# A change to a kernel

A Trainium2 kernel in Tile for eight cores. Each change is traced through the code before it is run; then its result is given, and at the end why.

## The inputs

From the reference program:

~~~python
D_MODEL = 1024
BATCH = 1
SEQ = 512
DEPTH = 2
MIX_WIDTH = D_MODEL
A_HEADS = 6
A_QK_DIM = 32
A_V_DIM = 2 * A_QK_DIM
A_WIDTH = A_HEADS * A_V_DIM
POOL_WINDOWS = (2, 4, 8, 16)
POOL_GROUP_DIM = 64
POOL_GROUPS = len(POOL_WINDOWS)
POOL_WIDTH = POOL_GROUPS * POOL_GROUP_DIM
C_HEADS = 6
C_KV_GROUPS = 2
C_HEADS_PER_GROUP = C_HEADS // C_KV_GROUPS
C_HEAD_DIM = 64
C_WIDTH = C_HEADS * C_HEAD_DIM
C_KV_WIDTH = C_KV_GROUPS * C_HEAD_DIM
CMP_BLOCK = 32
CMP_STRIDE = 16
SEL_BLOCK = 64
N_SEL = 16
WINDOW = 512
N_BRANCH = 3
FORCED_SCORE = 1.0e4
D_FF = 4 * D_MODEL
ROPE_THETA = 10000.0
LN_EPS = 1e-5
RMS_EPS = 1e-6
ALPHA = (2 * DEPTH) ** 0.25
BETA = (8 * DEPTH) ** -0.25
Q_BLOCK = 128
NSA_Q_BLOCK = 64
N_IN = sum(IN_SPLITS)
kernel_name = "hymba_diffattn_pool_nsa_deepnorm"
_drawn_inputs = setup_float32
def setup_float32(seed: int = 0) -> dict:
    key = jax.random.key(0)
    ks = jax.random.split(key, 22)
    def nrm(k, shape, s):
        return jax.random.normal(k, shape, jnp.float32) * s
    return {
        'x': nrm(ks[0], (BATCH, SEQ, D_MODEL), 1.0),
        'w_in': nrm(ks[1], (DEPTH, D_MODEL, N_IN), D_MODEL ** -0.5),
        'lam_q1': nrm(ks[2], (DEPTH, A_QK_DIM), 0.1),
        'lam_k1': nrm(ks[3], (DEPTH, A_QK_DIM), 0.1),
        'lam_q2': nrm(ks[4], (DEPTH, A_QK_DIM), 0.1),
        'lam_k2': nrm(ks[5], (DEPTH, A_QK_DIM), 0.1),
        'subln_g': 1.0 + nrm(ks[6], (DEPTH, A_V_DIM), 0.02),
        'w_pool': nrm(ks[7], (DEPTH, POOL_GROUPS, POOL_GROUP_DIM, POOL_GROUP_DIM), POOL_GROUP_DIM ** -0.5),
        'pool_scale': 1.0 + nrm(ks[8], (DEPTH, POOL_WIDTH), 0.1),
        'cmp_pe_k': nrm(ks[9], (DEPTH, CMP_BLOCK, C_HEAD_DIM), 0.1),
        'cmp_pe_v': nrm(ks[10], (DEPTH, CMP_BLOCK, C_HEAD_DIM), 0.1),
        'w_cmp_k': nrm(ks[11], (DEPTH, CMP_BLOCK, C_HEAD_DIM, C_HEAD_DIM), (CMP_BLOCK * C_HEAD_DIM) ** -0.5),
        'w_cmp_v': nrm(ks[12], (DEPTH, CMP_BLOCK, C_HEAD_DIM, C_HEAD_DIM), (CMP_BLOCK * C_HEAD_DIM) ** -0.5),
        'w_out': nrm(ks[13], (DEPTH, MIX_WIDTH, D_MODEL), BETA * MIX_WIDTH ** -0.5),
        'ln1_g': 1.0 + nrm(ks[14], (DEPTH, D_MODEL), 0.02),
        'ln1_b': nrm(ks[15], (DEPTH, D_MODEL), 0.02),
        'w_up': nrm(ks[16], (DEPTH, D_MODEL, D_FF), D_MODEL ** -0.5),
        'w_down': nrm(ks[17], (DEPTH, D_FF, D_MODEL), BETA * D_FF ** -0.5),
        'ln2_g': 1.0 + nrm(ks[18], (DEPTH, D_MODEL), 0.02),
        'ln2_b': nrm(ks[19], (DEPTH, D_MODEL), 0.02),
    }
def setup_float32(seed=0):
    import zlib
    import numpy as np
    out = dict(_drawn_inputs(seed))
    spreads = {}
    factors = {'lam_q1': 2.785,
     'lam_k1': 3.65,
     'lam_q2': 4.552,
     'subln_g': 8.0,
     'pool_scale': 2.735,
     'cmp_pe_k': 8.0,
     'cmp_pe_v': 3.469}
    for name, (base, spread) in spreads.items():
        noise = np.random.default_rng([zlib.crc32(name.encode()), seed]).standard_normal(out[name].shape)
        drawn = base * np.exp(spread * noise) if base else spread * noise
        out[name] = __import__('jax').numpy.asarray(drawn.astype(out[name].dtype))
    for name, factor in factors.items():
        out[name] = (out[name] * factor).astype(out[name].dtype)
    return out
def setup_inputs():
    return {k: jnp.asarray(v).astype(jnp.bfloat16) for k, v in setup_float32(0).items()}
~~~

## The kernel

This version passes the check below. Parts that the changes do not touch are left out, as marked.

~~~python
import math
import ml_dtypes
import numpy as np
from concourse import mybir
import concourse.bass as bass
BF = mybir.dt.bfloat16
F32 = mybir.dt.float32
AF = mybir.ActivationFunctionType
OP = mybir.AluOpType
AX = mybir.AxisListType
T = 512
D = 1024
DEPTH = 2
ALPHA = (2 * DEPTH) ** 0.25
LN_EPS = 1e-5
RMS_EPS = 1e-6
NEG = -1e30
BIG = 3.0e38
GROUPS = [list(range(8))]
def input_shard_spec():
    eight = ("core_a", "core_b", "hbm")
    return {
        "w_up": (None, None, eight),
        "w_down": (None, eight, None),
    }
class InOrder:
    def __init__(self, tc, eng):
        self._tc, self._eng = tc, eng
    def __getattr__(self, name):
        fn = getattr(self._eng, name)
        def call(*a, **k):
            ins = fn(*a, **k)
            self._tc.keep_in_program_order(ins)
            return ins
        return call
class Packer:
    def __init__(self):
        self.parts, self.off, self.w = [], {}, 0
    def add(self, name, arr):
        arr = np.asarray(arr, np.float32)
        arr = arr.reshape(arr.shape[0], arr.shape[1], -1) if arr.ndim > 2 else arr
        self.off[name] = (self.w, arr.shape[-1])
        self.parts.append(arr)
        self.w += arr.shape[-1]
    def array(self):
        return np.concatenate(self.parts, axis=-1)
def per_core_tables():
# ... lines 48 to 52 left out
    def tab(dim):
        inv = 1.0 / (10000.0 ** (np.arange(0, dim, 2, dtype=np.float64) / dim))
        ang = tq * inv[None, None, :]
        return np.cos(ang), np.sin(ang)
# ... lines 57 to 67 left out
        def tabh(dim):
            ang = th * (1.0 / (10000.0 ** (np.arange(0, dim, 2, dtype=np.float64) / dim)))[None, None, :]
            return np.cos(ang), np.sin(ang)
# ... lines 71 to 79 left out
    def mask(tqq, n):
        tk = (8 * np.arange(n)[None, :] + r).reshape(1, 1, 8 * n)
        return np.where(tk <= tqq, 0.0, NEG)
# ... lines 83 to 92 left out
    M = np.zeros((8, 128, 4, 4, 64), np.float32)
# ... lines 94 to 106 left out
def const_tables():
    pk = Packer()
    p = np.arange(128)
    pk.add("ident", np.eye(128, dtype=np.float32))
    pk.add("mA", (p[:, None] // 32 == np.arange(4)[None, :]).astype(np.float32))
    hh, qq = p // 64, p % 32
# ... lines 113 to 121 left out
def kernel(tc, ins, outs):
    nc = tc.nc
    out = outs[0]
    V, A, G, PE, SP = (InOrder(tc, e) for e in (nc.vector, nc.scalar, nc.gpsimd, nc.tensor, nc.sync))
# ... lines 126 to 132 left out
    with tc.sbuf_pool(name="sb", bufs=1) as sb, tc.sbuf_pool(name="wk", bufs=1) as wk, \
            tc.psum_pool(name="ps", bufs=1) as psp:
        cnt = [0]
        def S(shape, dt=BF, name=None):
            return sb.tile(shape, dt, name=name)
        BUFS = {"hs": 3, "ht": 3, "hu": 3, "KTh": 2, "gh": 2, "hr": 2, "xT": 2, "zb": 4, "xh": 2, "hid": 2, "part": 2, "lnt": 2, "lnst": 2, "lnjk": 2, "lnms": 2, "lnnv": 2, "lnrs": 2, "lny": 2,
                "sq": 2, "rst": 2, "Pt": 7, "PTC": 4, "PTA": 4, "Dg": 5, "rq": 4, "sm": 4, "rcp": 4}
        def W(shape, dt=BF, tag="w"):
            cnt[0] += 1
            return wk.tile(shape, dt, name=f"{tag}{cnt[0]}", tag=tag, bufs=BUFS.get(tag, 1))
        def P(nm, tag="S", dt=F32):
            cnt[0] += 1
            return psp.tile([128, 512 if dt == F32 else 1024], dt, name=f"P{nm}_{cnt[0]}", tag=f"b{tag}", bufs={"S": 3, "T": 3, "O": 2}[tag])
        ct = S([128, cb.shape[1]], name="ct")
        A.dma_start(out=ct[:], in_=cb_d[:, :])
        wdn = [S([128, 4, 1024], name="wdn")] * 2
        xs = wdn[0]
# ... lines 150 to 165 left out
        def side_loads():
            for l in range(DEPTH):
                A.dma_start(out=wg[:, l], in_=ins["w_in"][l].rearrange("(k p) c -> p k c", p=128)[:, :, 2560:2578])
            for k, nm in enumerate(("ln1_g", "ln1_b", "ln2_g", "ln2_b")):
                A.dma_start(out=lnv[:, k], in_=ins[nm][:, :].rearrange("l (n c) -> n l c", n=4))
        pct = S([128, pcb.shape[2]], name="pct")
        def C(name):
            o, w = co[name]
            return ct[:, o:o + w]
        def PC(name):
            o, w = pco[name]
            return pct[:, o:o + w]
        ident = C("ident")
        lamt = S([128, 4, 2, 32], name="lamt")
        prow = S([16, 64], name="prow")
        qrow = S([16, 128], name="qrow")
        wc = S([128, 2, 2, 4, 64], name="wc")
        invc = S([128, 2, 64], F32, name="invc")
# ... lines 184 to 186 left out
        lamc = S([128, 2], F32, name="lamc")
        G.memset(qrow[:], 0.0)
        def small_loads():
            SP.dma_start(out=pct[:], in_=pc_d[bass.ds(pid, 1)].rearrange("o p f -> (o p) f"))
            for kv, (pn, wn) in enumerate((("cmp_pe_k", "w_cmp_k"), ("cmp_pe_v", "w_cmp_v"))):
                wsrc = ins[wn][:, :, :, :].rearrange("l (a c) d e -> c d (l a) e", c=8)
                psrc = ins[pn][:, :, :].rearrange("l (a c) d -> c (l a) d", c=8)
                SP.dma_start(out=wc[0:64, kv].rearrange("p l a e -> p (l a) e"), in_=wsrc[bass.ds(pid, 1)].rearrange("o d a e -> (o d) a e"))
                SP.dma_start(out=prow[8 * kv:8 * kv + 8, :], in_=psrc[bass.ds(pid, 1)].rearrange("o a d -> (o a) d"))
        def param_loads():
            SP.dma_start(out=qrow[0:2, 0:64], in_=ins["subln_g"][:, :])
            SP.dma_start(out=qrow[2:6, :], in_=ins["pool_scale"][:, :].rearrange("l (a p) -> (l a) p", p=128))
            for k, nm in enumerate(("lam_q1", "lam_k1", "lam_q2", "lam_k2")):
                SP.dma_start(out=lamt[:, k].rearrange("p a b -> p (a b)"), in_=ins[nm][:, :].flatten().partition_broadcast(128))
        def more_loads():
            for l in range(DEPTH):
                for gp in range(2):
                    SP.dma_start(out=wpool[64 * gp:64 * gp + 64, l], in_=ins["w_pool"][l].rearrange("(a g) c d -> g c a d", g=2)[gp])
            SP.dma_start(out=pairM[:], in_=pair_d[:, :])
            SP.dma_start(out=invc[:].rearrange("p a b -> p (a b)"), in_=inv_d[bass.ds(pid, 1)].rearrange("o p f -> (o p) f"))
# ... lines 207 to 211 left out
        def gated(cell, o_ap, i_ap, gate):
            G.tensor_copy(cell, gate)
            SP.dma_start(out=o_ap, in_=i_ap)
        def load_wout(l, gate, *parts):
            w = ins["w_out"][l]
            for part in parts:
                if part < 2:
                    k0, k1 = ((0, 2), (2, 5))[part]
                    gated(wout[l][0:1, k0, 0:1], wout[l][:, k0:k1, :], w[128 * k0:128 * k1, :].rearrange("(k p) c -> p k c", p=128), gate)
                else:
                    for g in range(2):
                        r0 = 640 + 192 * g
                        gated(wout[l][64 * g:64 * g + 1, 5, 0:1], wout[l][64 * g:64 * g + 64, 5:8, :], w[r0:r0 + 192, :].rearrange("(j e) c -> e j c", e=64), gate)
        def load_ffn(l, gate, which=("up", "down")):
            for kk in range(2 if "up" in which else 0):
                gated(wup[l][0:1, 4 * kk, 0:1], wup[l][:, 4 * kk:4 * kk + 4], ins["w_up"][l].rearrange("(k p) c -> p k c", p=128)[:, 4 * kk:4 * kk + 4], gate)
            for kk in range(2 if "down" in which else 0):
                gated(wdn[l][0:1, 2 * kk, 0:1], wdn[l][:, 2 * kk:2 * kk + 2], ins["w_down"][l].rearrange("(k p) c -> p k c", p=128)[:, 2 * kk:2 * kk + 2], gate)
        def load_win1(gate, *pieces):
            src = ins["w_in"][1].rearrange("(k p) c -> p k c", p=128)
            for h, a, b in pieces:
                gated(w1[0:1, h, 0, a:a + 1], w1[:, h, :, a:b], src[:, :, 1280 * h + a:1280 * h + b], gate)
        VS = [S([128, 512], name=f"VS{l}") for l in range(DEPTH)]
        t1k = S([128, 384], name="t1k")
        t2k = S([128, 384], name="t2k")
        qC = S([128, 3, 2, 2, 32], name="qC")
        kcp = S([128, 2, 32], BF, name="kcp")
        epsl = S([128, 2], F32, name="epsl")
        V.memset(epsl[:, 0:1], LN_EPS)
# ... lines 241 to 245 left out
        PJ = S([128, 8, 160], name="PJ")
        KT = S([128, 8, 5, 64], name="KT")
        VL = S([128, 4, 512], name="VL")
        VH = S([128, 4, 384], name="VH")
        KC = S([128, 8, 64], BF, name="KC")
        XA = S([128, 8, 8, 64], name="XA")
        XF = [S([128, 8, 8, 32], name=f"XF{H}") for H in range(2)]
        RC = [S([128, 2, 1024], name=f"RC{H}") for H in range(2)]
        FIN = [t[:].rearrange("p r k i -> p r (k i)") for t in XF]
        shared = [t[:] for t in (PJ, KT, VL, VH, KC, *XF, *RC)]
        def transpose_x(zb, dst):
            pt = P("pt", "T", BF)
            for j in range(4):
                PE.transpose(pt[:, 128 * j:128 * j + 128], zb[:, 128 * j:128 * j + 128], ident)
            V.tensor_copy(dst[:].rearrange("p (n j) i -> p j n i", n=2), pt[:, 0:512].rearrange("p (j n i) -> p j n i", j=4, n=2))
        def keep_warm(n, src, tag="T"):
            wb = P("wb", tag)
            for _ in range(n):
                PE.matmul(wb[:], lhsT=src[:, 0:128], rhs=src, start=True, stop=True)
        def flat(t):
            return t[:].rearrange("p k i -> p (k i)")
        xT = W([128, 8, 64], tag="xT")
        small_loads()
        for j in range(4):
            keep_warm(1 - j // 2, ct[:, 0:512])
            for kh in range(2):
                pt = P("pt", "TTOTTOTO"[2 * j + kh], BF)
                for kk in range(4):
                    k = 4 * kh + kk
                    PE.transpose(pt[:, 128 * kk:128 * kk + 128], xs[:, j, 128 * k:128 * k + 128], ident)
                (V.tensor_copy if kh == 0 else A.copy)(XA[:, :, 4 * kh:4 * kh + 4, 16 * j:16 * j + 16].rearrange("p r k i -> p k r i"),
                                                       pt[:, 0:512].rearrange("p (k i r) -> p k r i", k=4, r=8))
# ... lines 278 to 281 left out
            def v4(ap, h):
                return ap.rearrange("p b (h e) -> p b h e", e=h)
# ... lines 284 to 289 left out
        class Norm:
            def __init__(self, acc, res, l, which):
                self.acc, self.res = acc, res
                self.g, self.b = lnp[:, l, 2 * which, :], lnp[:, l, 2 * which + 1, :]
            def s0(self):
                self.t = W([128, 256], F32, tag="lnt")
                self.st = W([128, 2], F32, tag="lnst")
                V.scalar_tensor_tensor(self.t[:], self.res, ALPHA, self.acc, OP.mult, OP.add, accum_out=self.st[:, 0:1])
                jk = W([128, 256], BF, tag="lnjk")
                A.activation(jk[:], self.t[:], AF.Square, accum_out=self.st[:, 1:2])
            def s1(self):
                self.pm = P("pm", "T")
                PE.matmul(self.pm[:, 0:2], lhsT=pairM[:], rhs=self.st[:], start=True, stop=True)
# ... lines 303 to 310 left out
            def s3(self):
                self.y = W([128, 256], BF, tag="lny")
                V.scalar_tensor_tensor(self.y[:], self.t[:], self.ms[:], self.g, OP.subtract, OP.mult)
            def s4(self):
                self.zb = W([128, 256], BF, tag="zb")
                V.scalar_tensor_tensor(self.zb[:], self.y[:], self.rs[:], self.b, OP.mult, OP.add)
                return self.zb[:]
            def s5(self, dst):
                pt = P("pt", "T", BF)
                for j in range(2):
                    PE.transpose(pt[:, 128 * j:128 * j + 128], self.zb[:, 128 * j:128 * j + 128], ident)
                V.tensor_copy(dst.rearrange("p (n j) i -> p j n i", n=4), pt[:, 0:256].rearrange("p (j n i) -> p j n i", j=2, n=4))
        with tc.collective(replica_groups=GROUPS, shared_outs=shared, sems=32) as cc:
            sem = iter(cc.sems)
            def send(*parts):
                s = next(sem)
                inc, dsts = 0, []
                for dst, src, pat in parts:
                    inc += cc.remote_dma_broadcast_einops(dst, src, remote_sem=s, **pat)
                    dsts.append(dst)
                cc.wait_inc(s, inc, acquire=dsts)
# ... lines 332 to 339 left out
            def gate_exp(pg):
                ge = W([128, 9], F32, tag="ge")
                V.tensor_scalar(ge[:], pg[:, 0:9], -1.0, 80.0, OP.mult, OP.min)
                A.activation(ge[:], ge[:], AF.Exp)
                return ge
            def gate_rec(ge):
                V.tensor_scalar(ge[:], ge[:], 1.0, None, OP.add)
                gates = W([128, 3, 3], F32, tag="gates")
                V.reciprocal(gates[:].rearrange("p j r -> p (j r)"), ge[:])
                V.tensor_tensor(gates[:, :, 0], gates[:, :, 0], PC("okr").to_broadcast([128, 3]), OP.mult)
                gb = W([128, 3, 3], tag="gateb")
                V.tensor_copy(gb[:].rearrange("p j r -> p (j r)"), gates[:].rearrange("p j r -> p (j r)"))
                return gates, gb
            def gate_c(gb):
                pgc = P("pgc", "T")
                for br in range(2):
                    for h in range(2):
                        PE.matmul(pgc[64 * br:64 * br + 64, 3 * h:3 * h + 3], lhsT=ident[:, 64 * h:64 * h + 64], rhs=gb[:, :, 1 + br], start=(h == 0), stop=(h == 1))
                gateC = W([128, 2, 3], F32, tag="gateC")
                V.tensor_copy(gateC[:].rearrange("p h j -> p (h j)"), pgc[:, 0:6])
                return gateC
            pjs = W([128, 8, 160], tag="pjs")
            pjb = [P("pj") for _ in range(3)]
            for n in range(2):
                for r in range(8):
                    b, o = r // 3, 160 * (r % 3)
                    for k in range(4 * n, 4 * n + 4):
                        for h in range(2):
                            PE.matmul(pjb[b][64 * h:64 * h + 64, o:o + 160], lhsT=XA[:, r, k, :], rhs=wT0[:, h, k, :],
                                      start=(r % 3 == 0 and k == 0), stop=(r in (2, 5, 7) and k == 7))
                    if n == 1 and r in (2, 5, 7):
                        dst = pjs[:, 3 * b:r + 1, :].rearrange("p r c -> p (r c)")
                        (A.copy if b != 1 else V.tensor_copy)(dst, pjb[b][:, 0:160 * (r % 3 + 1)])
            param_loads()
            send((PJ[:], pjs[:], dict(rearrange="R p S f -> S p R f")))
            for kv in range(2):
                G.tensor_copy(wc[64:128, kv].rearrange("p l a e -> p (l a e)"), wc[0:64, kv].rearrange("p l a e -> p (l a e)"))
            transpose_x(xb, xT)
            def norm_rows(k, tag):
                pl = P("pl", tag)
                PE.matmul(pl[:], lhsT=C("selN")[0:4, :], rhs=lnv[:, k].rearrange("n l c -> n (l c)"), start=True, stop=True)
                A.copy(lnp[:, :, k, :], pl[:].rearrange("p (l c) -> p l c", l=2))
            prx = P("prx", "O")
            for H in range(2):
                for m in range(4):
                    o = 64 * (m // 2) + 32 * H
                    PE.matmul(prx[32 * m:32 * m + 32, 256 * H:256 * H + 256], lhsT=ident[:, o:o + 32], rhs=xb[:, 256 * (m % 2):256 * (m % 2) + 256],
                              start=(H == 0), stop=(H == 1))
            A.copy(xr0[:].rearrange("p h c -> p (h c)"), prx[:])
            norm_rows(0, "O")
            ge = gate_exp(gate_matmul(0))
            for k in range(1, 4):
                norm_rows(k, "S")
            gcol = S([128, 2], F32, name="gcol")
            pscol = S([128, 2, 2], F32, name="pscol")
            lams = S([128, 2, 2], F32, name="lams")
            lame = S([128, 2, 2], F32, name="lame")
            def lambda_2():
                V.tensor_reduce(lams[:], lamp[:], AX.X, OP.add)
                A.activation(lame[:].rearrange("p a b -> p (a b)"), lams[:].rearrange("p a b -> p (a b)"), AF.Exp)
            def lambda_3():
                G.tensor_tensor(lamc[:], lame[:, 1, :], lame[:, 0, :], OP.subtract)
                for l in range(DEPTH):
                    li = 0.8 - 0.6 * math.exp(-0.3 * l)
                    G.tensor_scalar(lamc[:, l:l + 1], lamc[:, l:l + 1], -li, 1.0, OP.add, OP.mult)
                G.memset(lamc[0:32, :], 1.0)
                G.memset(lamc[64:96, :], 1.0)
            def lambda_4():
                for l in range(DEPTH):
                    li = 0.8 - 0.6 * math.exp(-0.3 * l)
                    for h in range(2):
                        V.tensor_scalar(gcol[64 * h:64 * h + 64, l:l + 1], ptq2[0:64, l:l + 1], 1.0 - li, None, OP.mult)
                V.tensor_copy(pscol[:].rearrange("p l a -> p (l a)"), ptq2[:, 2:6])
            ptq2 = P("ptq2", "T", BF)
            PE.transpose(ptq2[:, 0:16], qrow[:], ident[0:16, 0:16])
            class Head:
                def __init__(self):
                    self.w = {}
                def w_k(self, h, k):
                    if h == 0:
                        return ((0, w1[:, 0, k, 384:768]),)
                    w = w1[:, 1, k, 512:1280].rearrange("p (b t e) -> p b t e", t=2, e=128)
                    return ((0, w[:, 1:3, 0, :]), (256, w[:, 0, 0, :]))
                def w_q(self, h, k):
                    if h == 0:
                        return ((0, w1[:, 0, k, 0:384]),)
                    return ((0, w1[:, 1, k, 128:512].rearrange("p (g j e) -> p j g e", g=2, j=3)),)
                def proj(self, nm, H, ps=None):
                    ps = self.w[nm, H, "ps"] = P("p" + nm) if ps is None else ps
                    for kk in range(4):
                        ws = [(self.w_k if nm == "k" else self.w_q)(h, 4 * pa + kk) for pa in range(2) for h in range(2)]
                        for z in range(2):
                            for m, wl in enumerate(ws):
                                if z >= len(wl):
                                    continue
                                pa, h = m // 2, m % 2
                                o, rhs = wl[z]
                                n = 384 if len(wl) == 1 else (256, 128)[z]
                                r0 = 64 * h + 32 * pa
                                PE.matmul(ps[r0:r0 + 32, o:o + n], lhsT=xT[:, 4 * pa + kk, 32 * H:32 * H + 32], rhs=rhs,
                                          start=(kk == 0 and z == 0), stop=(kk == 3 and z == len(wl) - 1))
                def copy(self, nm, H):
                    t = self.w[nm, H] = W([128, 384], tag="hs")
                    A.copy(t[:], self.w[nm, H, "ps"][:, 0:384])
                    self.w[nm, H, 1], self.w[nm, H, 2] = W([128, 384], tag="ht"), W([128, 384], tag="hu")
                def rope(self, nm, H, h, e1=V):
                    r = slice(64 * h, 64 * h + 64)
                    rope_mul(self.w[nm, H][r, :].unsqueeze(1), 64 * h, (32, 64)[h], PC(f"cos{nm}{H}"), PC(f"sin{nm}{H}"),
                             self.w[nm, H, 1][r, :].unsqueeze(1), self.w[nm, H, 2][r, :].unsqueeze(1), e1, V)
                def fold(self, nm, H, bank, t, cols, o, first, last):
                    for i in (1, 2):
                        PE.matmul(bank[:, o:o + cols.stop - cols.start], lhsT=self.w[nm, H, i][:, 128 * t:128 * t + 128], rhs=C("eyeA")[:, cols],
                                  start=(first and i == 1), stop=(last and i == 2))
                def keys_t(self, H):
                    ptk = P("ptk", "T")
                    for t in range(3):
                        self.fold("k", H, ptk, t, slice(0, 64), 64 * t, t == 0, t == 2)
                    kts = W([128, 6, 32], tag="KTh")
                    A.copy(kts[:].rearrange("p a b -> p (a b)"), ptk[:, 0:192])
                    send((KT1[:, H], kts[:, 0:5, :], dict(repeat="R p a b -> S p R a b")))
                    if H == 0:
                        load_wout(1, kts[0:1, 0, 0:1], 2)
                    G.tensor_copy(self.kvT[:, 0, 32 * H:32 * H + 32], kts[:, 5, :])
                def queries_t(self, H):
                    ptq = [P("ptq", "T"), P("ptq", "T")]
                    for s_ in range(2):
                        for t in range(3):
                            self.fold("q", H, ptq[s_], t, slice(32 * s_, 32 * s_ + 32), 32 * t, t == 0, t == 2)
                    V.tensor_tensor(self.qA[:, :, H], ptq[0][:, 0:96].rearrange("p (t q) -> p t q", t=3).unsqueeze(2).to_broadcast([128, 3, 4, 32]),
                                    C("mA").unsqueeze(1).unsqueeze(3).to_broadcast([128, 3, 4, 32]), OP.mult)
                    for g in range(2):
                        r = slice(64 * g, 64 * g + 64)
                        A.copy(qC[r, :, H, g, :], ptq[1][r, 0:96].rearrange("p (t q) -> p t q", t=3))
                def values(self, ks, pv):
                    for k in ks:
                        w = w1[:, 1, k, 512:1280].rearrange("p (b t e) -> p b t e", t=2, e=128)
                        PE.matmul(pv[0:64, 0:512], lhsT=xT[:, k, :], rhs=w1[:, 0, k, 768:1280], start=(k == 0), stop=(k == 7))
                        PE.matmul(pv[64:128, 0:256], lhsT=xT[:, k, :], rhs=w[:, 1:3, 1, :], start=(k == 0), stop=False)
                        PE.matmul(pv[64:128, 256:384], lhsT=xT[:, k, :], rhs=w1[:, 1, k, 0:128], start=False, stop=False)
                        PE.matmul(pv[64:128, 384:512], lhsT=xT[:, k, :], rhs=w[:, 0, 1, :], start=False, stop=(k == 7))
                def gate_mm(self, H):
                    pg = self.w["g", H] = P("pgt", "T")
                    wr = wg[:, 1].rearrange("p k (g j r) -> p k g j r", g=2, j=3)
                    for k in range(8):
                        for br in range(2):
                            for g in range(2):
                                o = 32 * (2 * br + g)
                                PE.matmul(pg[o:o + 32, 0:3], lhsT=xT[:, k, 32 * H:32 * H + 32], rhs=wr[:, k, g, :, 1 + br], start=(k == 0), stop=(H == 0 and k == 7))
                    for k in range(8 if H == 1 else 0):
                        for half in range(2):
                            for g in range(2):
                                o = 32 * (2 * half + g)
                                PE.matmul(pg[o:o + 32, 3:6], lhsT=xT[:, k, 32 * half:32 * half + 32], rhs=wr[:, k, g, :, 0], start=False, stop=(k == 7))
                def gate_exp(self, H):
                    ge = self.w["e", H] = W([128, 6], F32, tag="gh")
                    n = 3 + 3 * H
                    V.tensor_scalar(ge[:, 0:n], self.w["g", H][:, 0:n], -1.0, 80.0, OP.mult, OP.min)
                    A.activation(ge[:, 0:n], ge[:, 0:n], AF.Exp)
                def gate_rec(self, H):
                    ge, n = self.w["e", H], 3 + 3 * H
                    V.tensor_scalar(ge[:, 0:n], ge[:, 0:n], 1.0, None, OP.add)
                    V.reciprocal(self.gs[:, 3 * H:3 * H + n], ge[:, 0:n])
                    if H == 1:
                        V.tensor_tensor(self.gs[:, 6:9], self.gs[:, 6:9], PC("okr").to_broadcast([128, 3]), OP.mult)
                def start(self):
                    self.kvT = W([128, 2, 64], tag="kvT")
                    self.qA = W([128, 3, 2, 4, 32], tag="qA")
                    self.gs = W([128, 9], F32, tag="gs")
            KT1 = KT[:].rearrange("p r a b -> p (r a b)").rearrange("p (h r a b) -> p h r a b", h=2, r=8, a=5)
            hd = Head()
            xres = [xr0[:, 0, :], xr0[:, 1, :]]
            for l in range(DEPTH):
                def keys(ka, ksw):
                    rope_mul(ka, 0, 32, PC("cosk"), PC("sink"), t1k[0:64, 0:384].unsqueeze(1), t2k[0:64, 0:384].unsqueeze(1), V, V)
                    rope_mul(ksw, 64, 64, PC("cosk"), PC("sink"), t1k[64:128, 0:256].rearrange("p (a e) -> p a e", a=2),
                             t2k[64:128, 0:256].rearrange("p (a e) -> p a e", a=2), V, V)
                def keys_t():
                    ptk = P("ptk", "T")
                    for t in range(3):
                        for i, tt in enumerate((t1k, t2k)):
                            PE.matmul(ptk[:, 128 * t:128 * t + 128], lhsT=tt[:, 128 * t:128 * t + 128], rhs=ident, start=(t == 0 and i == 0), stop=(t == 2 and i == 1))
                    KTs = W([128, 5, 64], tag="KTs")
                    V.tensor_copy(KTs[:].rearrange("p a b -> p (a b)"), ptk[:, 0:320])
                    send((KT[:], KTs[:], dict(repeat="R p a b -> S p R a b")))
                if l == 0:
                    t1q = W([128, 384], tag="t1q")
                    t2q = W([128, 384], tag="t2q")
                    qcp = W([128, 384], tag="qcp")
                def queries(qa, qc):
                    rope_mul(qa, 0, 32, PC("cosq"), PC("sinq"), t1q[0:64, :].unsqueeze(1), t2q[0:64, :].unsqueeze(1), V, V)
                    rope_mul(qc.unsqueeze(1), 64, 64, PC("cosq"), PC("sinq"), t1q[64:128, :].unsqueeze(1), t2q[64:128, :].unsqueeze(1), G, V)
                qA = W([128, 3, 2, 4, 32], tag="qA") if l == 0 else hd.qA
                def queries_t():
                    ptq = [P("ptq", "T"), P("ptq", "T")]
                    for s_ in range(2):
                        for t in range(3):
                            for i, tt in enumerate((t1q, t2q)):
                                PE.matmul(ptq[s_][:, 64 * t:64 * t + 64], lhsT=tt[:, 128 * t:128 * t + 128], rhs=ident[:, 64 * s_:64 * s_ + 64],
                                          start=(t == 0 and i == 0), stop=(t == 2 and i == 1))
                    def spread(h):
                        q3 = ptq[0][:, 0:192].rearrange("p (t h q) -> p h t q", t=3, h=2)[:, h]
                        V.tensor_tensor(qA[:, :, h], q3.unsqueeze(2).to_broadcast([128, 3, 4, 32]), C("mA").unsqueeze(1).unsqueeze(3).to_broadcast([128, 3, 4, 32]), OP.mult)
                    spread(0)
                    return spread, ptq[1][:, 0:192].rearrange("p (t q) -> p t q", t=3)
                def queries_c(q4):
                    for g in range(2):
                        r = slice(64 * g, 64 * g + 64)
                        A.copy(qC[r, :, :, g, :], q4[r, :, :].rearrange("p t (h q) -> p t h q", h=2))
                def compressed(kcm, vcm):
                    c1 = W([128, 128], tag="c1")
                    c2 = W([128, 128], tag="c2")
                    rope_mul(kcm.unsqueeze(1), 64, 64, PC("cosk"), PC("sink"), c1[64:128, :].unsqueeze(1), c2[64:128, :].unsqueeze(1), V, V)
                    return c1, c2, vcm
                def compressed_t(c1, c2, vcm):
                    ptc = P("ptc", "T")
                    i64 = ident[64:128, 64:128]
                    PE.matmul(ptc[:, 64:128], lhsT=vcm, rhs=i64, start=True, stop=False)
                    PE.matmul(ptc[:, 0:64], lhsT=c1[64:128, :], rhs=i64, start=False, stop=False)
                    PE.matmul(ptc[:, 0:64], lhsT=c2[64:128, :], rhs=i64, start=False, stop=True)
                    kvT = W([128, 2, 64], tag="kvT")
                    A.copy(kvT[:].rearrange("p a b -> p (a b)"), ptc[:, 0:128])
                    return kvT
                def compressed_mm(kvT):
                    pkc = P("pkc", "T")
                    for g in range(2):
                        lo = 64 * g
                        for kv in range(2):
                            kv2 = kvT[lo:lo + 64, kv, :].rearrange("p (n t) -> p t n", t=2)
                            for a in range(4):
                                PE.matmul(pkc[lo:lo + 64, 32 * kv:32 * kv + 31], lhsT=wc[lo:lo + 64, kv, l, a, :], rhs=kv2[:, a % 2, a // 2:a // 2 + 31],
                                          start=(kv == 0 and a == 0), stop=(kv == 1 and a == 3))
                    return pkc
                def compressed_m(pkc):
                    for kv in range(2):
                        V.tensor_scalar(kcp[:, kv, 0:31], pkc[:, 32 * kv:32 * kv + 31], pec[:, 2 * kv + l:2 * kv + l + 1], None, OP.add)
                    send((KC[:], kcp[:].rearrange("p a b -> p (a b)"), dict(repeat="R p f -> S p R f")))
                vpat = dict(repeat="R (k j) c -> S (R j) k c", sizes={"j": 16})
                VSl = VS[l]
                if l == 0:
                    PJf = PJ[:].rearrange("p r c -> p (r c)")
                    keys(PJf[0:64, 384:768].unsqueeze(1), PJf[64:128, 768:1280].rearrange("p (a w) -> p a w", a=2)[:, :, 0:128])
                    keys_t()
                    ptp = P("ptp", "T", BF)
                    PE.transpose(ptp[0:64, 0:16], prow[:], ident[0:16, 0:16])
                    prT = S([128, 16], name="prT")
                    for h in range(2):
                        V.tensor_copy(prT[64 * h:64 * h + 64, :], ptp[0:64, 0:16])
                    load_wout(0, pjs[0:1, 7, 0:1], 0)
                    more_loads()
                    keep_warm(4, ct[:, 0:512], "O")
                    A.copy(qcp[64:128, :].rearrange("p (j g e) -> p g j e", g=2, j=3), PJf[64:128, 128:512].rearrange("p (g j e) -> p g j e", g=2, j=3))
                    queries(PJf[0:64, 0:384].unsqueeze(1), qcp[64:128, :])
                    A.copy(VSl[64:128, 0:256].rearrange("p (a w) -> p a w", a=2), PJf[64:128, 768:1280].rearrange("p (a w) -> p a w", a=2)[:, :, 128:256])
                    A.copy(VSl[64:128, 256:384], PJf[64:128, 0:128])
                    cargs = compressed(PJf[64:128, 512:640], PJf[64:128, 640:768])
                    send((VL[:], PJf[0:64, 768:1280], vpat), (VH[:], VSl[64:128, 0:384], vpat))
                    for k in range(2):
                        G.tensor_tensor(lamp[:, k], lamt[:, 2 * k], lamt[:, 2 * k + 1], OP.mult)
                    gates, gb = gate_rec(ge)
                    kvT = compressed_t(*cargs)
                    spread, q4 = queries_t()
                    lambda_2()
                else:
                    hd.proj("k", 1)
                    hd.copy("k", 1)
                if l == 0:
                    lambda_3()
                    queries_c(q4)
                def early_0():
                    scale_masks()
                    compressed_m(pkc)
                def early_2():
                    if l == 0:
                        load_wout(l, kcp[0:1, 0, 0:1], 1, 2)
                    load_ffn(l, kcp[0:1, 0, 0:1])
                    if l == 0:
                        load_win1(kcp[0:1, 0, 0:1], (0, 384, 768))
                eyeL = W([128, 64], tag="eyeL")
                if l == 1:
                    pq, pv = P("pq", "O"), P("pv", "O")
                oH = [P("oH", "O"), P("oH", "O")]
                tiles = [(kind, x, H) for H in range(2) for kind in "AC" for x in range(3)]
                st = {}
                OFF = (0, 128, 256, 384)
                def gt():
                    return gates
                def scale_masks():
                    G.tensor_scalar(eyeL[:], C("eyeA"), lamc[:, l:l + 1], 1.0, OP.mult, OP.mult)
                def stage_s(i):
                    kind, x, H = tiles[i]
                    ps = P("s")
                    nk = (32, 64)[H]
                    sv = ps[:, 0:8 * nk]
                    def kt(a):
                        if l == 0:
                            return KT[:, :, a, 0:nk]
                        return KT1[:, 0, :, a, :] if H == 0 else KT1[:, :, :, a, :].rearrange("p h r i -> p r h i")
                    if kind == "A":
                        PE.matmul(sv, lhsT=qA[:, x, H].rearrange("p u q -> p (u q)"), rhs=kt(2 * x), start=True, stop=True)
                    else:
                        for br in range(2):
                            PE.matmul(sv[64 * br:64 * br + 64, :], lhsT=qC[:, x, H].rearrange("p g q -> p (g q)"), rhs=kt(1 + 2 * br), start=True, stop=True)
                    st[i] = (sv, nk, PC(("mLo", "mHi")[H]))
                def stage_e(i):
                    sv, nk, mask = st[i]
                    nm = W([128, 1], F32, tag="rq")
                    V.tensor_tensor_reduce(out=sv, in0=sv, in1=mask, scale=-1.0, scalar=BIG, op0=OP.add, op1=OP.min, accum_out=nm[:])
                    Pt = W([128, 4, 8, 16], tag="Pt")
                    sm = W([128, 1], F32, tag="sm")
                    A.activation(Pt[:, 0:nk // 16].rearrange("p k r a -> p r k a"), sv.rearrange("p (r k a) -> p r k a", r=8, a=16), AF.Exp, scale=-1.0, bias=nm[:], accum_out=sm[:])
                    st[i] = (Pt, sm)
                def stage_d(i):
                    kind, x, H = tiles[i]
                    Pt, sm = st[i]
                    rg = W([128, 1], F32, tag="rcp")
                    V.reciprocal(rg[:], sm[:])
                    Dg = W([128, 128], tag="Dg")
                    if kind == "A":
                        G.tensor_scalar(Dg[:, 0:64], eyeL[:], rg[:], 1.0, OP.mult, OP.mult)
                    else:
                        (V if i in (5, 10, 11) else G).tensor_scalar(Dg[:], ident, rg[:], gt()[1][:, H, x:x + 1], OP.mult, OP.mult)
                    st[i] = (Pt, Dg)
                def stage_t(i):
                    kind, x, H = tiles[i]
                    Pt, Dg = st[i]
                    pt = P("t", "T")
                    nkt = 2 + 2 * H
                    if kind == "A":
                        n = 64 * nkt
                        for kt in range(nkt):
                            PE.matmul(pt[:, 64 * kt:64 * kt + 64], lhsT=Pt[:, kt].rearrange("p r a -> p (r a)"), rhs=Dg[:, 0:64], start=(kt == 0), stop=(kt == nkt - 1))
                        dst = W([128, 256], tag="PTA")
                    else:
                        n = 128 * nkt - 64
                        d3 = Dg[:].rearrange("p (u q) -> p u q", u=4)
                        for kt in range(nkt):
                            rhs, w = (d3[:, :, 16:32], 64) if kt == nkt - 1 else (d3, 128)
                            PE.matmul(pt[:, OFF[kt]:OFF[kt] + w].rearrange("p (u q) -> p u q", u=4), lhsT=Pt[:, kt].rearrange("p r a -> p (r a)"), rhs=rhs,
                                      start=(kt == 0), stop=(kt == nkt - 1))
                        dst = W([128, 448], tag="PTC")
                    st[i] = (pt, dst, n)
                def stage_v(i):
                    pt, dst, n = st[i]
                    (A.copy if i in (3, 5, 6, 9, 10, 11) else V.tensor_copy)(dst[:, 0:n], pt[:, 0:n])
                    st[i] = dst
# ... lines 685 to 712 left out
                def rms_1(H):
                    sq = bk["sq", H] = W([128, 96], tag="sq")
                    A.activation(sq[:], oH[H][:, 0:96], AF.Square)
                def rms_2(H):
                    bk["ms", H] = P("pms", "T")
                    PE.matmul(bk["ms", H][:, 0:96], lhsT=C("bones"), rhs=bk["sq", H][:], start=True, stop=True)
                def rms_2b(H):
                    rst = bk["rst", H] = W([128, 96], F32, tag="rst")
                    A.activation(rst[:], bk["ms", H][:, 0:96], AF.Ln, bias=epsl[:, 1:2])
                    A.activation(rst[:], rst[:], AF.Exp, scale=-0.5)
                def rms_3(H):
                    V.scalar_tensor_tensor(mixT[:, H, 0:3, :].rearrange("p a q -> p (a q)"), oH[H][:, 0:96], gcol[:, l:l + 1], bk["rst", H][:], OP.mult, OP.mult)
                def mix_c(H):
                    V.tensor_copy(mixT[:, H, 5:8, :].rearrange("p a q -> p (a q)"), oH[H][:, 96:192])
                def cmp_s():
                    bk["ks"] = P("pks", "T")
                    for r in range(8):
                        PE.matmul(bk["ks"][:, 0:64], lhsT=ident, rhs=KC[:, r, :], start=(r == 0), stop=(r == 7))
                    A.copy(kcs[:], bk["ks"][:, 0:64])
                def cmp_1():
                    bk["sc"], bk["vc"] = P("psc", "T"), P("pvc", "T")
                    for j in range(3):
                        PE.matmul(bk["sc"][:, 32 * j:32 * j + 32], lhsT=qC[:, j].rearrange("p h g q -> p (h g q)"), rhs=kcs[:, 0:32], start=(j == 0), stop=(j == 2))
                    PE.matmul(bk["vc"][0:32, 0:128], lhsT=kcs[:, 32:64], rhs=ident, start=True, stop=True)
                def cmp_2():
                    V.tensor_tensor(sx[:], bk["sc"][:, 0:96].rearrange("p (j n) -> p j n", j=3), PC("mCmp").unsqueeze(1).to_broadcast([128, 3, 32]), OP.add)
                    V.tensor_reduce(ncm[:], sx[:], AX.X, OP.max, negate=True)
                    A.copy(vcT[:], bk["vc"][0:32, 0:128])
                def cmp_3():
                    G.tensor_tensor(sx[:], sx[:], ncm[:].unsqueeze(2).to_broadcast([128, 3, 32]), OP.add)
                def cmp_4():
                    A.activation(pce[:].rearrange("p j n -> p (j n)"), sx[:].rearrange("p j n -> p (j n)"), AF.Exp)
                def cmp_5():
                    V.tensor_reduce(cs[:], pce[:], AX.X, OP.add)
                    V.reciprocal(cs[:], cs[:])
                    G.tensor_tensor(cs[:], cs[:], gt()[0][:, :, 0], OP.mult)
                    G.tensor_tensor(pcw[:], pce[:], cs[:].unsqueeze(2).to_broadcast([128, 3, 32]), OP.mult)
                def cmp_6():
                    bk["tw"] = P("ptw", "T")
                    for j in range(3):
                        PE.matmul(bk["tw"][0:32, 128 * j:128 * j + 128], lhsT=pcw[:, j, :], rhs=ident, start=(j == 0), stop=(j == 2))
                def cmp_7(H):
                    V.tensor_copy(pwT[:, :, H].rearrange("p j g q -> p j (g q)"), bk["tw"][0:32, 0:384].rearrange("p (j h x) -> p h j x", j=3, h=2)[:, H])
                def cmp_8(H):
                    for g in range(2):
                        PE.matmul(oH[H][64 * g:64 * g + 64, 96:192], lhsT=vcT[:, 64 * g:64 * g + 64], rhs=pwT[:, :, H, g, :], start=False, stop=True)
# ... lines 759 to 766 left out
                def pool_2():
                    V.tensor_tensor(yT[:], bk["py"][:, 0:128].rearrange("p (a q) -> p a q", a=2), invc[:], OP.mult)
                def pool_3():
                    bk["pb"] = pb = P("pb", "T")
                    for gp in range(2):
                        for pr in range(2):
                            r = slice(64 * gp, 64 * gp + 64)
                            PE.matmul(pb[r, 64 * pr:64 * pr + 64], lhsT=wpool[r, l, pr, :], rhs=yT[r, pr, :], start=(pr == 0), stop=(pr == 1))
                def pool_4():
                    for pr in range(2):
                        V.tensor_scalar(mixT[:, :, 3 + pr, :], bk["pb"][:, 64 * pr:64 * pr + 64].rearrange("p (h q) -> p h q", h=2), pscol[:, l, pr:pr + 1], None, OP.mult)
                po = {}
                def out_proj(H, ks):
                    if H not in po:
                        po[H] = P("po")
                    for k in ks:
                        for n in range(4):
                            PE.matmul(po[H][32 * n:32 * n + 32, 0:256], lhsT=mixT[:, H, k, :], rhs=wout[l][:, k, 256 * n:256 * n + 256], start=(k == 3), stop=(k == (7, 2)[H]))
                qf = qA[:].rearrange("p t h u q -> p (t h u q)")
                def spare(n, bank, lo=192, **flags):
                    for _ in range(n):
                        PE.matmul(bank[:, lo:lo + 256], lhsT=qf[:, 0:128], rhs=qf[:, 0:256], **flags)
                OPEN = dict(start=False, stop=False)
                def warm(n):
                    spare(n, oH[1], start=True, stop=True)
                def lead():
                    stage_s(0)
                    stage_s(1)
                    hd.proj("q", 1, pq)
                    scale_masks()
                    stage_e(0)
                    hd.copy("q", 1)
                    stage_e(1)
                    hd.rope("k", 1, 0)
                    hd.rope("k", 1, 1)
                    hd.rope("q", 1, 1, G)
                    hd.values(range(4), pv)
                    stage_s(2)
                    stage_d(0)
                    hd.keys_t(1)
                    stage_d(1)
                    stage_s(3)
                    hd.values(range(4, 6), pv)
                    stage_e(2)
                    hd.rope("q", 1, 0)
                    stage_t(0)
                    hd.values(range(6, 8), pv)
                    A.copy(VSl[:], pv[:])
                    stage_e(3)
                    stage_v(0)
                    stage_d(2)
                    hd.queries_t(1)
                    send((VL[:], VSl[0:64, :], vpat), (VH[:], VSl[64:128, 0:384], vpat))
                    stage_s(4)
                    stage_t(1)
                    stage_s(5)
                    warm(3)
                    stage_e(4)
                    stage_v(1)
                    stage_d(3)
                    ptc = P("ptc", "T")
                    PE.matmul(ptc[:, 0:64], lhsT=VSl[64:128, 384:512], rhs=ident[64:128, 64:128], start=True, stop=True)
                    A.copy(hd.kvT[:, 1, :], ptc[:, 0:64])
                    stage_e(5)
                    stage_t(2)
                    stage_s(6)
                    pkc = compressed_mm(hd.kvT)
                    hd.gate_mm(1)
                    stage_d(4)
                    stage_e(6)
                    compressed_m(pkc)
                    stage_s(7)
                    stage_d(5)
                    stage_v(2)
                    stage_t(3)
                    stage_v(3)
                    hd.gate_exp(1)
                    warm(4)
                if l == 0:
                    stage_s(0)
                    for i in range(6):
                        stage_s(i + 1)
                        stage_e(i)
                        if i >= 2:
                            stage_d(i - 2)
                        if i >= 4:
                            stage_v(i - 4)
                        if i >= 3:
                            stage_t(i - 3)
                        if i == 0:
                            spread(1)
                            pec = S([128, 4], F32, name="pec")
                            pk0 = P("pk0", "T")
                            for g in range(2):
                                r = slice(64 * g, 64 * g + 64)
                                for c4 in range(4):
                                    kv, ll = c4 // 2, c4 % 2
                                    for a in range(4):
                                        col = 8 * kv + 4 * ll + a
                                        PE.matmul(pk0[r, c4:c4 + 1], lhsT=wc[r, kv, ll, a, :], rhs=prT[r, col:col + 1], start=(c4 == 0 and a == 0), stop=(c4 == 3 and a == 3))
                            V.tensor_copy(pec[:], pk0[:, 0:4])
                            pkc = compressed_mm(kvT)
                            early_0()
                        if i == 1:
                            gates = gates, gate_c(gb)
                        if i == 3:
                            lambda_4()
                        if i == 2:
                            early_2()
                        if i < 4:
                            keep_warm(1, ct[:, 0:512])
                        else:
                            warm(1)
                else:
                    gates = hd.gs[:, 6:9].unsqueeze(2), hd.gs[:, 0:6].rearrange("p (h j) -> p h j", h=2)
                    lead()
                stage_pv(0)
                if l == 0:
                    cmp_s()
                    stage_s(7)
                    stage_e(6)
                    stage_d(4)
                    stage_d(5)
                    stage_v(2)
                    stage_t(3)
                    stage_v(3)
                stage_pv(1)
                if l == 1:
                    cmp_s()
                stage_s(8)
                stage_e(7)
                if l == 1:
                    early_2()
                    hd.gate_rec(1)
                stage_t(4)
                stage_v(4)
                pool_1()
                stage_pv(2)
                cmp_1()
                pool_2()
                rms_1(0)
                stage_t(5)
                stage_v(5)
                stage_pv(3)
                stage_s(9)
                stage_e(8)
                cmp_2()
                cmp_3()
                stage_d(6)
                warm(2)
                stage_pv(4)
                rms_2(0)
                cmp_4()
                stage_pv(5)
                stage_s(10)
                stage_e(9)
                cmp_5()
                stage_d(7)
                rms_2b(0)
                stage_t(6)
                stage_v(6)
                pool_3()
                warm(2)
                cmp_6()
                stage_s(11)
                stage_e(10)
                cmp_7(0)
                rms_3(0)
                pool_4()
                warm(1)
                cmp_8(0)
                stage_d(8)
# ... lines 939 to 989 left out
                def r3(ap):
                    return ap.rearrange("p (r t a) -> p r t a", t=2, r=8)
                def up(H, f):
                    u = P("up", "S" if f < 3 else "O")[:, 0:256]
                    for k in range(8):
                        PE.matmul(u, lhsT=wup[l][:, k, 128 * f:128 * f + 128], rhs=XF[H][:, :, k, :], start=(k == 0), stop=(k == 7))
                    return u
                def act(H, f, u):
                    hr = W([128, 256], F32, tag="hr")
                    A.activation(hr[:], u, AF.Relu)
                    V.tensor_tensor(hid[H][:, f, :].rearrange("p (t r a) -> p r t a", t=2, r=8), r3(hr[:]), r3(u), OP.mult)
# ... lines 1001 to 1019 left out
                def reduce(H):
                    pr_ = P("pr", "O")
                    for t in range(2):
                        for n in range(4):
                            PE.matmul(pr_[32 * n:32 * n + 32, 0:256], lhsT=sel[:, t, :], rhs=RC[H][:, t, 256 * n:256 * n + 256], start=(t == 0), stop=(t == 1))
                    return pr_[:, 0:256]
# ... lines 1026 to 1072 left out
                if not last:
                    hd.rope("k", 0, 1)
                    keep_warm(2, RC[1][:, 1, 0:512])
                n2[1].s1()
                if not last:
                    hd.rope("q", 0, 0)
                    keep_warm(2, RC[1][:, 1, 0:512])
                    hd.keys_t(0)
                    hd.gate_mm(0)
                    keep_warm(2, RC[1][:, 1, 0:512])
                n2[1].s2()
                n2[1].s3()
# ... lines 1085 to 1101 left out
~~~

## The check

Each version is built for the chip and then run in the instruction-level simulator with its race detector on. The run must end, and the outputs must be finite and agree with the reference within bounds. A version can fail by a data race, a semaphore race, a deadlock, NaN or inf, wrong values, a read of memory that it has not written, or a refusal by the build. The simulator fills memory that was never written with NaN and refuses most reads of bytes that still belong to an earlier tile. Tile gives a tile its slot at its first write; tiles of one tag take their slots in the order in which the code first writes them, while other ready work may be reordered; a deadlock over slots is found when the kernel is built.

## Change 1, to the kernel above

~~~diff
--- before.py
+++ after.py
@@ -405,13 +405,13 @@
                 G.memset(lamc[0:32, :], 1.0)
                 G.memset(lamc[64:96, :], 1.0)
             def lambda_4():
+                ptq2 = P("ptq2", "T", BF)
+                PE.transpose(ptq2[:, 0:16], qrow[:], ident[0:16, 0:16])
                 for l in range(DEPTH):
                     li = 0.8 - 0.6 * math.exp(-0.3 * l)
                     for h in range(2):
                         V.tensor_scalar(gcol[64 * h:64 * h + 64, l:l + 1], ptq2[0:64, l:l + 1], 1.0 - li, None, OP.mult)
                 V.tensor_copy(pscol[:].rearrange("p l a -> p (l a)"), ptq2[:, 2:6])
-            ptq2 = P("ptq2", "T", BF)
-            PE.transpose(ptq2[:, 0:16], qrow[:], ident[0:16, 0:16])
             class Head:
                 def __init__(self):
                     self.w = {}
@@ -540,6 +540,7 @@
                         q3 = ptq[0][:, 0:192].rearrange("p (t h q) -> p h t q", t=3, h=2)[:, h]
                         V.tensor_tensor(qA[:, :, h], q3.unsqueeze(2).to_broadcast([128, 3, 4, 32]), C("mA").unsqueeze(1).unsqueeze(3).to_broadcast([128, 3, 4, 32]), OP.mult)
                     spread(0)
+                    keep_warm(2, ct[:, 0:512], "O")
                     return spread, ptq[1][:, 0:192].rearrange("p (t q) -> p t q", t=3)
                 def queries_c(q4):
                     for g in range(2):
@@ -596,6 +597,7 @@
                     for k in range(2):
                         G.tensor_tensor(lamp[:, k], lamt[:, 2 * k], lamt[:, 2 * k + 1], OP.mult)
                     gates, gb = gate_rec(ge)
+                    keep_warm(2, ct[:, 0:512], "O")
                     kvT = compressed_t(*cargs)
                     spread, q4 = queries_t()
                     lambda_2()
@@ -607,7 +609,6 @@
                     queries_c(q4)
                 def early_0():
                     scale_masks()
-                    compressed_m(pkc)
                 def early_2():
                     if l == 0:
                         load_wout(l, kcp[0:1, 0, 0:1], 1, 2)
@@ -855,6 +856,8 @@
                             stage_t(i - 3)
                         if i == 0:
                             spread(1)
+                            early_0()
+                        if i == 1:
                             pec = S([128, 4], F32, name="pec")
                             pk0 = P("pk0", "T")
                             for g in range(2):
@@ -864,14 +867,13 @@
                                     for a in range(4):
                                         col = 8 * kv + 4 * ll + a
                                         PE.matmul(pk0[r, c4:c4 + 1], lhsT=wc[r, kv, ll, a, :], rhs=prT[r, col:col + 1], start=(c4 == 0 and a == 0), stop=(c4 == 3 and a == 3))
-                            V.tensor_copy(pec[:], pk0[:, 0:4])
                             pkc = compressed_mm(kvT)
-                            early_0()
-                        if i == 1:
                             gates = gates, gate_c(gb)
                         if i == 3:
                             lambda_4()
                         if i == 2:
+                            V.tensor_copy(pec[:], pk0[:, 0:4])
+                            compressed_m(pkc)
                             early_2()
                         if i < 4:
                             keep_warm(1, ct[:, 0:512])
~~~

### Trace

1. The diff, in its order.
 - `lambda_4`: `ptq2` (PSUM tag bT, bf16) and its transpose of `qrow` move inside, from before `class Head`.
 - `queries_t`: adds `keep_warm(2, ct[:, 0:512], "O")`, one tile of tag bO (2 slots).
 - l == 0 block: adds the same call before `compressed_t`.
 - `early_0`: loses `compressed_m(pkc)`, keeping `scale_masks()`.
 - Tile loop: `early_0()` stays at i == 0. The `pec` allocation, the `pk0` matmuls and `compressed_mm` move to i == 1. The copy into `pec` and `compressed_m(pkc)` move to i == 2, ahead of `early_2()`.

2. Is `ptq2` read before it is written, or under a missing name? Inside `lambda_4`, `P(...)` and `PE.transpose(ptq2[:, 0:16], qrow[:], ident[0:16, 0:16])` precede the reads of columns 0:2 and 2:6. `qrow` was zeroed by `G.memset` and filled by `param_loads()` earlier. The outputs `gcol` and `pscol` are first used by `rms_3` and `pool_4`, after the loop. The 16 bf16 output columns form whole 4-byte pairs, which the Trainium skill (PSUM) says land at their own addresses. This is sound.

3. Do the two bO tiles find slots? bO has 2. Earlier holders are `prx`, read by `A.copy`, one `pl` from `norm_rows(0, "O")`, also read by `A.copy`, and the earlier `keep_warm(4, ..., "O")`. All those reads precede in program order and need nothing later from PE. A `wb` has no reader, so it frees after its matmuls. `oH[0]` and `oH[1]` are first written later, by `warm(1)` at i = 4 and `stage_pv(0)`. The operands are `ct[:, 0:128]` and `ct[:, 0:512]`, with one 512-column fp32 bank out; each matmul has start and stop. Nothing else shares that bank.

4. Can bT (3 slots) lock up?
 - Before the loop: `ptc` is freed by `A.copy`, `ptq[1]` by `queries_c`, `ptq[0]` by `spread(1)` at i = 0. The `wb` at the end of i = 0 takes a third slot.
 - i = 1: `pk0`, `pkc` and `pgc` fill three slots. `pgc` is read by the copy into `gateC` at once; `pk0` and `pkc` stay held.
 - End of i = 1: `keep_warm(1, ...)` needs a fourth bT tile. If it gets `pgc`'s slot, it waits for the `gateC` copy. If slots rotate, it waits for the `pec` copy of i = 2, which is later in the text.

5. Does that second case form a cycle? PE would stop at the i = 1 `wb`. V at i = 2, before `V.tensor_copy(pec[:], pk0[:, 0:4])`, runs `stage_e(2)` and the reciprocal of `stage_d(0)`. `stage_e(2)` reads the bank of `stage_s(2)`, issued at the top of i = 1, before the `wb`. The reciprocal needs `sm` from A's Exp of `stage_e(0)`, which needs no PE work later than `stage_s(0)`. The `pec` copy needs the `pk0` matmuls, also before the `wb`. So V proceeds and PE is released; no cycle on either rule.

6. Later trips: at i = 2 the `pkc` reads by `compressed_m` free it. At i = 3: `stage_t(0)` holds one slot, `ptq2` one until `lambda_4`'s V reads, `wb` one. At i = 4 `stage_v(0)` comes before `stage_t(1)`. At i = 5, `stage_v(1)` comes before `stage_t(2)`. No more than three are needed.

7. Is `pec` or `pkc` used too soon? `compressed_m` reads `pec[:, 2 * kv + l:...]` just after its copy on V, which Tile orders. All four `pec` columns were written over both halves, `r` covering 0:64 and 64:128. At l = 1, `lead` calls `compressed_m` itself and `pec` persists in the bufs=1 pool.

8. Does `kcp` still precede its users? `early_2()` gates on `kcp[0:1, 0, 0:1]` after `compressed_m` in the same branch. No other `send` lies between the old and new places, so the semaphore sequence is unchanged. `KC` is first read by `cmp_s()` after `stage_pv(0)`. Its receive wait comes with the send at i = 2, earlier than that. The issuing engine of the wait is not printed, but each core sends before it waits.

9. Is `eyeL` ready? `scale_masks()` at i = 0 reads `lamc`, made by `lambda_3()` before the loop, and `stage_d(0)` first reads `eyeL` at i = 2. `gates` is still a pair from i = 1, and the first C-kind `stage_d(3)` comes at i = 5.

10. `compressed_mm(kvT)` at i = 1: tag kvT has one buffer, and the next allocation is in `hd.start()`, not called in any printed line before this. `wc` and `prT` were complete before the loop.

11. Weighing: no fault was found. The riskiest new access is the i = 1 `wb` on bT while `pk0` and `pkc` are held; it closes because the `pec` copy depends only on PE work issued earlier. The forecast is that it passes, with `stage_pv`, `gate_matmul` and `pool_1` unseen.

Verdict before the run: it passes the check (chance of passing: 90 in 100).

### Result

The version passed the check.

## Why change 1 passed

A near version deadlocked:

~~~text
concourse.bass_interp.DeadlockException: Deadlock detected!
Tile Ppgc_70_629 (needed by I-630, InstMatmult from kernel.py::32) is waiting for a slot of tag 'bT' of pool 'ps' (bufs=3); all of that tag's slots are held by Ppk0_68_579, Ppkc_69_612, Pptq2_26_443.
If the tiles on a line above must be live at the same time, raise bufs= for their tag or give some of them another tag.
Core 0, ins I-631, InstMatmult from kernel.py::32 deadlocked waiting for instruction I-630, InstMatmult from kernel.py::32 to start in instruction I-631
Core 0, ins I-632, InstMatmult from kernel.py::32 deadlocked waiting for instruction I-631, InstMatmult from kernel.py::32 to start in instruction I-632
[cut]
~~~

From that version to this one:

~~~diff
--- before.py
+++ after.py
@@ -406,4 +406,6 @@
                 G.memset(lamc[64:96, :], 1.0)
             def lambda_4():
+                ptq2 = P("ptq2", "T", BF)
+                PE.transpose(ptq2[:, 0:16], qrow[:], ident[0:16, 0:16])
                 for l in range(DEPTH):
                     li = 0.8 - 0.6 * math.exp(-0.3 * l)
@@ -411,6 +413,4 @@
                         V.tensor_scalar(gcol[64 * h:64 * h + 64, l:l + 1], ptq2[0:64, l:l + 1], 1.0 - li, None, OP.mult)
                 V.tensor_copy(pscol[:].rearrange("p l a -> p (l a)"), ptq2[:, 2:6])
-            ptq2 = P("ptq2", "T", BF)
-            PE.transpose(ptq2[:, 0:16], qrow[:], ident[0:16, 0:16])
             class Head:
                 def __init__(self):
~~~

Tag bT has three slots. At i == 1 the code first writes `pk0`, then `pkc`, then `pgc` inside `gate_c(gb)`. The first two stay live until i == 2, when `V.tensor_copy(pec[:], pk0[:, 0:4])` and `compressed_m(pkc)` read them. So `pgc` needs the third slot at once.

The line that leaves it free is `ptq2 = P("ptq2", "T", BF)` inside `lambda_4`, which runs at i == 3, after both reads.

In the near version `ptq2` was written before `class Head` and stayed live until the reads in `lambda_4`. Its message names exactly this: `Ppgc_70_629` waits for tag 'bT' while `Ppk0_68_579`, `Ppkc_69_612` and `Pptq2_26_443` hold all slots. No later read could free one. Every V call goes through `keep_in_program_order`, and V's `gateC` copy, which needs `pgc`, stands before the `pec` copy, the `compressed_m` reads and the `lambda_4` reads. V waits for PE and PE waits for a slot.

The deciding rule, from the message and the code, is that a slot returns only after its tile's last access, and that when all slots of the tag are held, some holder's last access must not queue behind the waiting tile's consumer on an in-order engine. In this version `pgc` gets its slot, its copy frees it, and the following `wb` can start.

On a chip. No chip run of this version is shown, and a pass in the simulator leaves that open.

The trace in hindsight. The forecast was right. Step 4 decided it with "`pk0`, `pkc` and `pgc` fill three slots", though no step says that the move of `ptq2` makes room, and step 11 ranks `wb` above `pgc`.

Step 4's "takes a third slot" holds only while `ptq[1]` and `ptq[0]` are still unread: both reads stand earlier in the text, but PE's `wb` does not wait for them. Step 3's "Earlier holders are" list omits three `pt` tiles from "TTOTTOTO", each freed by its V or A copy.

Step 8's "each core sends before it waits" is a guess about an engine wait: `cc.wait_inc` by default executes nothing, and later accesses to the acquired `KC` wait. Step 4's doubt over rotation is harmless, as step 5 shows. `stage_pv`, `gate_matmul` and `pool_1` stayed unseen.

To carry over. When a change delays the readers of PSUM tiles in a tag with few slots, list every tile of that tag live at each new first write, long-lived ones included. If they fill all the slots, check that some holder's last reader does not stand behind the new tile's consumer on an in-order engine.
